# A change to a kernel

A Trainium2 kernel in raw Bass. Each change is traced through the code before it is run; then its result is given, and at the end why.

## The inputs

From the reference program:

~~~python
D_MODEL = 1024
BATCH = 1
SEQ = 512
DEPTH = 2
NORM_EPS = 1e-6
N_BUCKETS = 32
MAX_DISTANCE = 128
N_ATTN_HEADS = 8
SSM_HEADS = 8
SSM_HEAD_DIM = 64
SSM_D_INNER = SSM_HEADS * SSM_HEAD_DIM
SSM_GROUPS = 2
SSM_STATE = 128
SSM_CONV = 4
SSM_CHUNK = 128
SSM_CONV_CH = SSM_D_INNER + 2 * SSM_GROUPS * SSM_STATE
DSA_HEADS = N_ATTN_HEADS
DSA_HEAD_DIM = 64
IDX_HEADS = 4
IDX_DIM = 64
DSA_TOPK = 256
DSA_Q_BLOCK = 128
EVEN_SPLITS = (SSM_D_INNER, SSM_CONV_CH, SSM_HEADS, DSA_HEADS * DSA_HEAD_DIM, DSA_HEAD_DIM, DSA_HEAD_DIM, IDX_HEADS * IDX_DIM, IDX_DIM, IDX_HEADS)
EVEN_COLS = sum(EVEN_SPLITS)
EVEN_MIX = SSM_D_INNER + DSA_HEADS * DSA_HEAD_DIM
NSA_HEADS = N_ATTN_HEADS
NSA_KV_GROUPS = 2
NSA_HEAD_DIM = 128
NSA_KV_DIM = NSA_KV_GROUPS * NSA_HEAD_DIM
CMP_BLOCK = 32
CMP_STRIDE = 16
SEL_BLOCK = 64
SEL_TOPN = 16
WINDOW = 512
NSA_Q_BLOCK = 32
ODD_SPLITS = (NSA_HEADS * NSA_HEAD_DIM,) + (NSA_KV_DIM,) * 6 + (3 * NSA_HEADS,)
ODD_COLS = sum(ODD_SPLITS)
~~~

The reference program's inputs, by name, type and shape:

~~~text
x: float32 [1, 512, 1024]
rel_bias: float32 [32, 8]
attn_norm: float32 [2, 1024]
ffn_norm: float32 [2, 1024]
even_w_in: float32 [1, 1024, 2508]
even_conv_w: float32 [1, 4, 1024]
even_conv_b: float32 [1, 1024]
even_dt_bias: float32 [1, 8]
even_a_log: float32 [1, 8]
even_d_skip: float32 [1, 8]
even_ssm_norm: float32 [1, 512]
even_q_norm: float32 [1, 64]
even_k_norm: float32 [1, 64]
even_w_out: float32 [1, 1024, 1024]
odd_w_in: float32 [1, 1024, 2584]
odd_q_norm: float32 [1, 128]
odd_kc_norm: float32 [1, 128]
odd_ks_norm: float32 [1, 128]
odd_kw_norm: float32 [1, 128]
odd_cmp_pos_k: float32 [1, 32, 128]
odd_cmp_pos_v: float32 [1, 32, 128]
odd_cmp_k_w1: float32 [1, 4096, 128]
odd_cmp_k_w2: float32 [1, 128, 128]
odd_cmp_v_w1: float32 [1, 4096, 128]
odd_cmp_v_w2: float32 [1, 128, 128]
odd_w_out: float32 [1, 1024, 1024]
moe_router_group: float32 [2, 1024, 4]
moe_router_expert: float32 [2, 4, 1024, 8]
moe_w_gate: float32 [2, 32, 1024, 512]
moe_w_up: float32 [2, 32, 1024, 512]
moe_w_down: float32 [2, 32, 512, 1024]
~~~

## The kernel

This version passes the check below. Parts that the changes do not touch are left out, as marked.

~~~python
from contextlib import ExitStack, contextmanager
import numpy as np
import concourse.bass as bass
from concourse import mybir
F32 = mybir.dt.float32
BF16 = mybir.dt.bfloat16
I32 = mybir.dt.int32
ALU = mybir.AluOpType
ACT = mybir.ActivationFunctionType
AX = mybir.AxisListType
P = 128
SEQ, DM = 512, 1024
NT = SEQ // P
KD = DM // P
EPS = 1e-6
NEG = -1e30
CLAMP = 1e20
TAKEN = -3e38
NB, HEADS = 32, 8
BIAS_W = 2 * SEQ
TW = SEQ + P * (NT - 1)
SH, SD, SN, SG = 8, 64, 128, 2
# ... lines 23 to 40 left out
OG, OD = 2, 128
# ... lines 42 to 49 left out
MG, EPG = 4, 8
NE = MG * EPG
FF = 512
NA = 2 * SEQ
CAP = 64
AWAY = 1000
NX = (NA - 1) // (CAP + 1)
NBLK = NE + NX
ROWS = NBLK * CAP
NR = MG + NE
FH = FF // 2
EW = 2 * KD * FF + (FF // P) * DM
RING = 3
TRIPS = NE // RING
MORE = SEQ // CAP - 1
O_RING = 0
O_X = RING * EW
O_HT = O_X + NT * DM
O_ROWS = O_HT + KD * SEQ
# ... lines 69 to 85 left out
class Chain:
    def __init__(self, eng, sem):
        self.eng, self.sem, self.n, self.term = eng, sem, 0, None
# ... lines 89 to 95 left out
    def loose(self, ins):
        self.n += 1
        ins.then_inc(self.sem, 1)
# ... lines 99 to 117 left out
def past(name):
    return COUNTS_ON[name][1] if name in COUNTS_ON else 0
# ... lines 120 to 122 left out
    def sb(self, name, shape, dt=F32):
        return self.ctx.enter_context(self.nc.sbuf_tensor(name, shape, dt))
# ... lines 125 to 129 left out
def bcast_rows(ap, n, parts=P):
    return bass.AP(ap.tensor, ap.offset, [[0, parts], [1, n]])
def split(ap, *dims):
    names = "abcd"[:len(dims)]
    return ap.rearrange(f"p ({' '.join(names)}) -> p {' '.join(names)}", **dict(zip(names, dims)))
def build(nc, ins, out):
    ctx = ExitStack()
    with ctx:
        ctx.enter_context(nc.allow_non_contiguous_dma(reason="small parameters, channels onto partitions"))
        env = Env(nc, ctx)
        sb, S = env.sb, env.s
        dram = lambda name, shape: nc.dram_tensor(name, shape, F32, kind="Internal").ap()
        arena = sb("arena", [P, ARENA])
        bank = [ctx.enter_context(nc.psum_tensor(f"bank{n}", [P, 512], F32)) for n in range(8)]
        def at(off, *dims):
            n = int(np.prod(dims))
            return split(arena[:, off:off + n], *dims) if len(dims) > 1 else arena[:, off:off + n]
        bias_row_d = dram("bias_row_d", [HEADS, BIAS_W])
        y_d = [dram(f"y_d{n}", [2 * NA, 512]) for n in range(2)]
        ident = sb("ident", [P, P])
# ... lines 150 to 154 left out
        score_base = sb("score_base", [P, SEQ])
        minus1 = sb("minus1", [P, 3])
        nhalf = sb("nhalf", [P, 36])
# ... lines 158 to 164 left out
        gain = sb("gain", [P, DM])
        ss = sb("ss", [P, NT])
        rstd = sb("rstd", [P, NT])
        def half_of(ap):
            return ap.bitcast(BF16)
        HB = DM // 2
# ... lines 171 to 186 stand in the diff
            for i in range(NT):
                x_ready(act, i)
                nc.scalar.activation(rows[:, i, :], xt[:, i, :], ACT.Square,
# ... lines 190 to 201 stand in the diff
            nc.vector.scalar_tensor_tensor(rows[:, i, :], xt[:, i, :], rstd[:, i:i + 1], gain[:], ALU.mult,
                                           ALU.mult).then_inc(S("norm_row"), 1)
# ... lines 204 to 206 left out
        def turn_pe(pe, tag, src, ready, then=None):
            for i in range(NT + 1):
# ... lines 209 to 213 left out
                for half in range(2):
                    if i >= 2:
                        pe.wait_ge(S(f"turn_out{half}"), NT * TURN[tag] + i - 1)
# ... lines 217 to 219 left out
                    mm.then_inc(S("turned"), 1)
                if then and i >= 1:
                    then(i - 1)
        def turn_evac(eng, tag, dst, i, half):
            eng.wait_ge(S("turned"), 2 * NT * TURN[tag] + 2 * i + half + 1)
            d = dst[:, 4 * half:4 * half + 4, i * P:(i + 1) * P]
            b = split(bank[(2 * i + half) % 4][:, :], 4, P)
            ins_ = nc.vector.tensor_copy(d, b) if half else nc.scalar.activation(d, b, ACT.Copy)
            ins_.then_inc(S(f"turn_out{half}"), 1)
        def turned(eng, tag):
            eng.wait_ge(S("turn_out0"), NT * (TURN[tag] + 1))
            eng.wait_ge(S("turn_out1"), NT * (TURN[tag] + 1))
        TILE_PAIRS = ((0, NT - 1), tuple(range(1, NT - 1)))
        TILES = [i for pair in TILE_PAIRS for i in pair]
        score_bank = [bank[0], bank[1], bank[6], bank[7]]
        class Attention:
# ... lines 236 to 290 left out
            def turn(self, pe, u):
                if u["n"] - 2 in self.by_n:
                    self.copied(pe, self.by_n[u["n"] - 2])
                b = bank[2 + u["n"] % 2]
                if "m" in u:
                    pe.wait_ge(self.sem("ex"), u["a"] + 1)
                    for kt, w in self.tiles(u):
                        mm = nc.tensor.transpose(b[0:w, kt * P:(kt + 1) * P],
                                                 self.p[:, u["a"] % 4, kt * P:kt * P + w], ident[:])
                else:
                    self.finished(pe, u["needs"])
                    if u["ready"]:
                        pe.wait_ge(*u["ready"])
                    for k in range(4):
                        mm = nc.tensor.transpose(b[:, k * P:(k + 1) * P], u["src"][:, k * P:(k + 1) * P], ident[:])
                mm.then_inc(self.sem("tr"), 1)
# ... lines 307 to 328 left out
            def copy_out(self, eng, u):
                eng.wait_ge(self.sem("tr"), u["n"] + 1)
                b = bank[2 + u["n"] % 2]
                if "m" in u:
                    if u["a"] - 2 >= self.base["a"]:
                        eng.wait_ge(self.sem("pv"), u["a"] - 1)
                    w, nk = min(P, u["L"]), len(self.tiles(u))
                    d, s_ = self.pT[0:w, u["a"] % 2, 0:nk, :], split(b[0:w, 0:nk * P], nk, P)
                else:
                    d, s_ = u["dst"], split(b[:, :], 4, P)
                ins_ = nc.scalar.activation(d, s_, ACT.Copy) if u["copy"] == "act" else nc.vector.tensor_copy(d, s_)
                ins_.then_inc(self.sem(f"copied_{u['copy']}"), 1)
            def act(self, act):
                for t in range(len(self.all) + 2):
                    if t >= 2 and self.all[t - 2]["copy"] == "act":
                        self.copy_out(act, self.all[t - 2])
                    if t < len(self.seq) and "m" in self.seq[t]:
# ... lines 346 to 350 left out
                        nc.scalar.activation(p, p, ACT.Exp, bias=self.negm[:, u["a"] % 4:u["a"] % 4 + 1], scale=-1.0,
                                             accum_out=self.sums[:, u["m"] % 4, u["b"]:u["b"] + 1]).then_inc(self.sem("ex"), 1)
            def dve(self, dve, link):
                N = len(self.seq)
                for t in range(N + 5):
                    if t < N and "m" in self.seq[t]:
# ... lines 357 to 361 left out
                        ins_ = nc.vector.tensor_tensor_reduce(
                            out=self.p[:, u["a"] % 4, 0:L], in0=score_bank[u["a"] % 4][:, 0:L], in1=u["bias"],
                            scale=-1.0, scalar=3e38, op0=ALU.add, op1=ALU.min, accum_out=negm)
                        if u.get("clamp"):
                            link(ins_)
                            ins_ = nc.vector.tensor_scalar(negm, negm, CLAMP, None, ALU.min)
                        ins_.then_inc(self.sem("lg"), 1)
# ... lines 369 to 378 left out
            def pool(self, pool):
                for u in self.seq:
                    if u.get("b") == self.NB - 1:
# ... lines 382 to 392 stand in the diff
            nt = f"m{L}n"
            att.scored(pe, att.after["a"] - 1)
            def project(half, i):
# ... lines 396 to 400 left out
                if n >= 4:
                    pe.wait_ge(S(f"{tag}_add"), past(f"{tag}_add") + n - 3)
                for k in range(KD):
# ... lines 404 to 464 stand in the diff
            for half in range(2):
                for i in range(NT):
                    n = half * NT + i
                    dve.wait_ge(S(f"{tag}_mm"), past(f"{tag}_mm") + n + 1)
# ... lines 469 to 504 stand in the diff
        xtok = at(e0, NT, DI)
        btok = at(e0 + NT * DI, NT, SG * SN)
# ... lines 507 to 542 left out
        relb = sb("relb", [NB + 1, HEADS])
        conv_w = sb("conv_w", [P, TAPS, CT])
        conv_b = sb("conv_b", [P, CT])
# ... lines 546 to 554 stand in the diff
        EV_CHUNKS = [[(C_IQ, EVEN_COLS - C_IQ)], [(C_XBC, 512)], [(C_XBC + 512, 512)], [(C_Z, DI)], [(C_Q, HEADS * HD)]]
        W_TOK = IH * ID + ID
# ... lines 557 to 568 left out
        def even_sp(sp):
            for i in range(NT):
                sp.dma_start(xt[:, i, :], ins["x"][0, i * P:(i + 1) * P, :]).then_inc(S("x_in"), 16)
            sp.dma_start(gain[:], bcast_rows(ins["attn_norm"][0, :], DM)).then_inc(S("gain_in"), 16)
# ... lines 573 to 577 left out
            sp.dma_start(relb[0:NB, :], ins["rel_bias"]).then_inc(S("table_in"), 16)
            sp.dma_start(table[0:NB + 1, :], ins["bucket_table"]).then_inc(S("table_in"), 16)
            load_chunk(sp, 1, EV_CHUNKS, w_in, ew, "ep", CHUNK_JOBS)
            sp.dma_start(conv_b[:], ins["even_conv_b"][0].rearrange("(c p) -> p c", p=P)).then_inc(S("par_in"), 16)
# ... lines 582 to 879 left out
        def even_pool(pool):
# ... lines 881 to 914 left out
            for c in range(CT):
                pool.wait_ge(S("taps"), TAPS * (c + 1))
                for k in range(1, TAPS):
                    ins_ = g_.tensor_tensor(xbcS[:, c, :], xbcS[:, c, :], tap[c % 2][:, k - 1, :], ALU.add)
# ... lines 919 to 939 left out
        def even_dve(dve, link):
# ... lines 941 to 974 left out
            v_.tensor_tensor(to_end[:], alast[:], acum[:], ALU.subtract).then_inc(S("acum"), 1)
# ... lines 976 to 991 left out
            def ssm_row(i):
                dve.wait_ge(S("y_rstd"), i + 1)
                for g in range(SG):
                    cs = slice(g * 256, (g + 1) * 256)
                    ins_ = v_.scalar_tensor_tensor(rows_m[:, 0, i, cs], y_t[:, cs], ssg[:, g:g + 1], ssm_gain[:, cs],
# ... lines 997 to 1059 left out
        def mix_turn(tile, half, src, dst, needs, copy, ready=None):
# ... lines 1061 to 1097 left out
        assert o0 <= O_OW and 6 * SEQ <= 2 * OG * CB * NC
        ow = [at(O_OW + n * KD * 512, KD, 512) for n in range(3)]
# ... lines 1100 to 1106 stand in the diff
        qk_gain = sb("qk_gain", [P, 4])
        posT = sb("posT", [P, 2, CB])
# ... lines 1109 to 1115 left out
        def odd_sp(sp):
            sp.wait_ge(S("m_x"), 2 * NT)
            for n, name in enumerate(("odd_cmp_k_w1", "odd_cmp_v_w1")):
                sp.dma_start(cw1[n], ins[name][0].rearrange("(r d) h -> d r h", d=OD)).then_inc(S(f"cw1_in{n}"), 16)
            for n, name in enumerate(("odd_q_norm", "odd_ks_norm", "odd_kw_norm", "odd_kc_norm")):
                sp.dma_start(qk_gain[:, n:n + 1], ins[name][0].rearrange("(p c) -> p c", c=1)).then_inc(S("opar_in"), 16)
            for n, name in enumerate(("odd_cmp_pos_k", "odd_cmp_pos_v")):
                sp.dma_start(posT[:, n, :], ins[name][0].rearrange("r d -> d r")).then_inc(S("opar_in"), 16)
            for n, name in enumerate(("odd_cmp_k_w2", "odd_cmp_v_w2")):
                sp.dma_start(cw2[:, n, :], ins[name][0]).then_inc(S("opar_in"), 16)
# ... lines 1126 to 1130 left out
            sp.dma_start(o_wo[1], ins["odd_w_out"][0, :, 512:1024].rearrange("(k p) c -> p k c", p=P)).then_inc(S("oo_w1"), 16)
# ... lines 1132 to 1282 left out
        def odd_dve(dve, link):
            v_ = nc.vector
            norm_turns(dve, "n2")
            for i in range(NT):
                dve.wait_ge(S("op_ev"), past("op_ev") + K_K + i + 1)
                for q in range(2):
                    k_ = krows[:, q, i, :]
                    link(v_.tensor_tensor(ojunk, k_, k_, ALU.mult))
                    ins_ = v_.tensor_reduce(oss[:, i, HEADS + 2 * q:HEADS + 2 * q + 2], split(ojunk, OG, OD), AX.X, ALU.add)
# ... lines 1292 to 1339 left out
        def odd_weigh(a, pool, u):
# ... lines 1341 to 1343 left out
            nc.gpsimd.tensor_tensor(c_, c_, minus1[:], ALU.pow).then_inc(S("recip"), 1)
# ... lines 1345 to 1364 left out
        odd_att = Attention("oa", O_ORDER, odd_branches,
                            {**{18 + n: [odd_turn(TILES[n // 2], n % 2)] for n in range(4)},
                             26: [odd_turn(TILES[2], 0)], 27: [odd_turn(TILES[3], 0)],
# ... lines 1368 to 1390 stand in the diff
        oh_g = at(r0, NT, MG); r0 += NT * MG
        es = at(r0, NT, EPG); r0 += NT * EPG
        oh_e = at(r0, 2, NT, EPG); r0 += 2 * NT * EPG
# ... lines 1394 to 1425 stand in the diff
        def down_weights(sp, t, layer, e, u):
            src = ins["moe_w_down"][layer, bass.ds(e, 1)].rearrange("e (h p j) d -> p (e h) (j d)", h=2, j=2)
            sp.dma_start(wd[u].rearrange("p (h j) d -> p h (j d)", h=2), src).then_inc(S(f"{t}_wd{u}"), 16)
        def weights(sp, t, layer, e, u):
            for h in range(2):
                half_weights(sp, t, layer, e, u, h)
            down_weights(sp, t, layer, e, u)
# ... lines 1433 to 1445 stand in the diff
        def turn_rows():
            for j in range(4):
                mm = nc.tensor.transpose(bank[0][:, j * P:(j + 1) * P], xe[:, j::4], ident[:])
# ... lines 1449 to 1482 left out
        def ones_for(dve, t, c, e):
            dve.wait_ge(S(f"{t}_picked"), c + 1)
            pick_ones(e).then_inc(S(f"{t}_ones"), 1)
# ... lines 1486 to 1491 left out
        def picked(pe, t, c):
            pick_begin(pe, t, c)
            pick_end(pe, t, c)
# ... lines 1495 to 1512 left out
        def down(pe, t, c, cu, u):
# ... lines 1514 to 1535 left out
        def per_expert(eng, L, body, first=None):
# ... lines 1537 to 1549 left out
        def fence(eng, t, L):
            eng.wait_ge(S(f"{t}_yfree"), NE * (L + 1) + RING)
        def further(eng, t, layer, body, first=None, last=None, none=None):
            eng.wait_ge(S("m_routed"), past("m_routed") + layer + 1)
# ... lines 1554 to 1572 left out
            eng.nop()
        def moe_sp(sp, L, mixed, prev_norm, att):
# ... lines 1575 to 1580 stand in the diff
                             ins["moe_router_expert"][L, g].rearrange("(k p) e -> p k e", p=P)).then_inc(S(f"{t}_rw"), 16)
            att.done(sp)
# ... lines 1583 to 1591 stand in the diff
                sp.wait_ge(S(f"{t}_gu"), c + 1 + L * NE)
# ... lines 1593 to 1599 stand in the diff
                next_weights(u, u)
            with sp.Fori(1, TRIPS - 1) as it:
                for u in range(RING):
# ... lines 1603 to 1607 left out
            def body(j):
                sp.wait_ge(S(f"{x}_step"), j * X_STEPS + 1)
                e = sp.value_load(more_i[0:1, bass.ds(j + 1, 1)], min_val=0, max_val=NE - 1)
# ... lines 1611 to 1617 stand in the diff
            pe.sem_inc(S(f"{x}_step"), 1)
            if L == 0:
                pe.sem_inc(S(f"{t}_dn"), 1)
                pe.sem_inc(S(f"{t}_hturn"), 1)
                pe.sem_inc(S(f"{t}_xturn"), 1)
                pe.sem_inc(S(f"{t}_picked"), 1)
            pe.wait_ge(S(f"{t}_oh"), past("m_oh") + L + 1)
            for i in range(NT):
                for j in range(i + 1):
                    mm = nc.tensor.matmul(bank[5][:, i * NE:(i + 1) * NE], (tri_strict if j == i else onesb)[:], oh_sum[:, j, :],
                                          start=(j == 0), stop=(j == i))
# ... lines 1629 to 1638 stand in the diff
                for n in range(2 * NT):
                    mm = nc.tensor.matmul(bank[5][:, 0:NE], flat(is_slot[:, n]), named[:, n, :],
                                          start=(n == 0), stop=(n == 2 * NT - 1))
                mm.then_inc(S(f"{t}_slots"), 1)
            def body(e, c, cu, u, after):
# ... lines 1644 to 1649 left out
                if after >= 2:
                    pick_begin(pe, t, c + 2)
# ... lines 1652 to 1657 stand in the diff
                x_step(pe, x, j, X_ONES)
                pick_rows()
# ... lines 1660 to 1676 left out
        def moe_act(act, L):
            t, x = "m", f"mx{L}"
            if L == 0:
                act.sem_inc(S(f"{t}_xT"), 1)
# ... lines 1681 to 1692 stand in the diff
                    rows_out(act, t, c + 1)
                if after >= 1:
# ... lines 1695 to 1700 stand in the diff
                x_step(act, x, j, X_SLOTS)
                copy_picked().then_inc(S(f"{x}_step"), 1)
# ... lines 1703 to 1707 left out
                nc.scalar.activation(yb[:, 0, :], bank[3][:, :], ACT.Copy).then_inc(S(f"{x}_step"), 1)
            further(act, t, L, more, last=lambda n: wait_apart(act, (S(f"{x}_step"), n * X_STEPS + 1)),
                    none=lambda: fence(act, t, L))
            for i in range(NT):
# ... lines 1712 to 1718 stand in the diff
                scatter_y(t, L, e % RING, e)
                pool.wait_ge(S(f"{t}_yout"), 16 * (L * NE + e + 1))
                pool.sem_inc(S(f"{t}_yfree"), 1)
            def more(j):
                x_step(pool, x, j, X_COPIED)
                pool.sem_inc(S(f"{x}_copied"), 1)
                scatter_y(x, L, 0, NE)
                pool.wait_ge(S(f"{x}_yout"), 16 * (j + 1))
                pool.sem_inc(S(f"{x}_step"), 1)
            further(pool, t, L, more)
        def moe_dve(dve, L, link):
            t, x = "m", f"mx{L}"
            v_ = nc.vector
# ... lines 1732 to 1739 stand in the diff
            def first_max(vals, n, mx, onehot):
                link(v_.tensor_reduce(mx.unsqueeze(2), vals, AX.X, ALU.max))
                link(v_.tensor_tensor(eqs[:, :, 0:n], vals, bc(mx, n), ALU.is_equal))
                link(v_.scalar_tensor_tensor(cand[:, :, 0:n], eqs[:, :, 0:n], -100.0,
                                             iota32[:, 0:n].unsqueeze(1).broadcast_to((P, NT, n)), ALU.mult, ALU.add))
# ... lines 1745 to 1777 stand in the diff
            link(v_.tensor_reduce(xn.unsqueeze(2), cmp_, AX.X, ALU.add))
# ... lines 1779 to 1784 stand in the diff
                    split(prod.rearrange("p a b -> p (a b)"), 2, NT, NE)[:, k], oh[:, k], place, ALU.mult))
            link(v_.tensor_reduce(pos.unsqueeze(2), prod, AX.X, ALU.add))
# ... lines 1787 to 1796 left out
            for r in range(2):
                ins_ = v_.tensor_tensor(is_slot[:, :, r, :], pos.unsqueeze(2).broadcast_to((P, 2 * NT, CAP)),
# ... lines 1799 to 1804 stand in the diff
            link(v_.tensor_tensor(cmpx, xend.unsqueeze(1).broadcast_to((P, NX, NE)), iota32[:, 0:NX].unsqueeze(2).broadcast_to((P, NX, NE)), ALU.is_le))
            link(v_.tensor_reduce(more_f[:, 1:].unsqueeze(2), cmpx, AX.X, ALU.add))
            link(v_.tensor_copy(more_f[:, 0:1], xend[:, NE - 1:NE]))
            link(v_.tensor_scalar(more_i[:], more_f, float(NE - 1), None, ALU.min))
            dve.sem_inc(S(f"{t}_routed"), 1)
# ... lines 1810 to 1816 left out
            def more(j):
# ... lines 1818 to 1824 left out
                v_.tensor_tensor(pick, x_slot[:, 0:NT, 0, :], x_slot[:, NT:, 0, :], ALU.add).then_inc(S(f"{x}_step"), 1)
# ... lines 1826 to 1899 left out
~~~

## The check

Each version is built for the chip and then run in the instruction-level simulator with its race detector on. The run must end, and the outputs must be finite and agree with the reference within bounds. A version can fail by a data race, a semaphore race, a deadlock, NaN or inf, wrong values, a read of memory that it has not written, or a refusal by the build. The simulator fills memory that was never written with NaN and refuses most reads of bytes that still belong to an earlier tile.

## Change 1, to the kernel above

~~~diff
--- before.py
+++ after.py
@@ -171,16 +171,17 @@
         spare = [at(O_HT + n * HB, HB) for n in range(8)]
         parts = [[half_of(spare[n]) for n in range(4)],
                  [half_of(spare[4 + n]) for n in range(4)],
-                 [half_of(score_base[:]), half_of(at(O_ROWS, HB)), half_of(gain[:, 0:HB]), half_of(gain[:, HB:DM])]]
+                 [half_of(score_base[:]), half_of(at(O_ROWS, HB)), half_of(at(O_ROWS + HB, HB)), half_of(gain[:, HB:DM])]]
         mT = at(2 * EW + 2 * KD * FF, KD, SEQ)
-        O_ROUTE = 2 * EW + KD * FF
-        rT = at(O_ROUTE, SEQ)
+        O_ROUTE = 3 * EW - DM
+        gcol = sb("gcol", [P, KD])
+        ss1 = sb("ss1", [P, NT])
         router_w = [sb(f"router_w{n}", [P, KD, NR]) for n in range(2)]
         xt = at(O_X, NT, DM)
         hT = at(O_HT, KD, SEQ)
         rows = at(O_ROWS, NT, DM)
         NORM = {"n0": 0, "m0n": 1, "n2": 2, "m1n": 3}
-        TURN = {"n0": 0, "m0n": 1, "n2": 2, "m1n": 3}
+        TURN = {"n0": 0, "n2": 1}
         def rows_ready(eng, tag, tiles):
             eng.wait_ge(S("norm_row"), NT * NORM[tag] + tiles)
         def norm_act(act, tag, x_ready):
@@ -190,12 +191,28 @@
                                      accum_out=ss[:, i:i + 1]).then_inc(S("norm_sq"), 1)
         def norm_pool(pool, tag):
             for i in range(NT):
-                n = NT * NORM[tag] + i + 1
+                n = NT * TURN[tag] + i + 1
                 pool.wait_ge(S("norm_sq"), n)
                 s_ = ss[:, i:i + 1]
                 nc.gpsimd.tensor_scalar(s_, s_, 1.0 / DM, EPS, ALU.mult, ALU.add).then_inc(S("norm_ms"), 1)
                 pool.wait_ge(S("norm_ms"), n)
                 nc.gpsimd.tensor_tensor(rstd[:, i:i + 1], s_, nhalf[:, 0:1], ALU.pow).then_inc(S("norm_rstd"), 1)
+        def mix_pool(pool, L):
+            pool.wait_ge(S("m_rw"), past("m_rw") + 16 * 6 * (L + 1))
+            nc.gpsimd.tensor_tensor(router_w[L][:], router_w[L][:], gcol[:].unsqueeze(2).broadcast_to((P, KD, NR)),
+                                    ALU.mult).then_inc(S("m_rws"), 1)
+            for i in range(NT):
+                pool.wait_ge(S("mix_sq"), NT * (2 * L + 1) + i + 1)
+                s_, n = ss[:, i:i + 1], 2 * (NT * L + i)
+                nc.gpsimd.tensor_tensor(s_, s_, ss1[:, i:i + 1], ALU.add).then_inc(S("mix_ms"), 1)
+                pool.wait_ge(S("mix_ms"), n + 1)
+                nc.gpsimd.tensor_scalar(s_, s_, 1.0 / DM, EPS, ALU.mult, ALU.add).then_inc(S("mix_ms"), 1)
+                pool.wait_ge(S("mix_ms"), n + 2)
+                nc.gpsimd.tensor_tensor(rstd[:, i:i + 1], s_, nhalf[:, 0:1], ALU.pow).then_inc(S("norm_rstd"), 1)
+                if i == 1:
+                    low_part(pool, nc.gpsimd, L, 0)
+            low_part(pool, nc.gpsimd, L, 1)
+            low_part(pool, nc.gpsimd, L, 2)
         def norm_row(dve, tag, i):
             dve.wait_ge(S("norm_rstd"), NT * NORM[tag] + i + 1)
             dve.wait_ge(S("gain_in"), 16 * (NORM[tag] + 1))
@@ -382,11 +399,15 @@
                         pool.wait_ge(self.sem("ex"), u["a"] + 1)
                         self.finished(pool, u["m"] - 4)
                         self.weigh(self, pool, u).then_inc(self.sem("coef"), 1)
-        def route_out(i, n):
-            b, c = (bank[5], 0) if i == NT - 1 else (bank[3], i * P)
-            return b[0:NR, c:c + n * P]
-        def mix_turn_bank(i, half):
-            return bank[(2 * i + half) % 3]
+        MIX_TURNS = [(i, half) for half in range(2) for i in range(NT)]
+        MIX_LAST = 2 * NT - 1
+        def mix_turn_bank(n, k=0):
+            return bank[(n + (n == MIX_LAST and k >= 2)) % 3]
+        def mix_turned(eng, L, n):
+            if n % 2 == 0 or n == MIX_LAST:
+                eng.wait_ge(S("mix_out0"), (NT + 1) * L + (n + 1) // 2 + 1)
+            if n % 2:
+                eng.wait_ge(S("mix_out1"), NT * L + n // 2 + 1)
         def mix_bank(n):
             return bank[4 + (n + 2) % 4]
         def outproj_pe(pe, att, tag, mixT, wo, L):
@@ -404,61 +425,72 @@
                     mm = nc.tensor.matmul(mix_bank(n)[:, :], mixT[:, k, i * P:(i + 1) * P], wo[half][:, k, :],
                                           start=(k == 0), stop=(k == KD - 1))
                 mm.then_inc(S(f"{tag}_mm"), 1)
-            def turn(i):
-                rows_ready(pe, nt, i + 1)
-                for half in range(2):
-                    if 2 * i + half >= 3:
-                        pe.wait_ge(S(f"turn_out{1 - half}"), NT * TURN[nt] + (2 * i + half - 3) // 2 + 1)
-                    for k in range(4):
-                        mm = nc.tensor.transpose(mix_turn_bank(i, half)[:, k * P:(k + 1) * P],
-                                                 rows[:, i, (4 * half + k) * P:(4 * half + k + 1) * P], ident[:])
-                    mm.then_inc(S("turned"), 1)
-            def route(i):
-                if i == 0:
-                    pe.wait_ge(S("m_rw"), past("m_rw") + 16 * 5 * (L + 1))
-                for half in range(2):
-                    pe.wait_ge(S(f"turn_out{half}"), NT * TURN[nt] + i + 1)
-                for k in range(KD):
-                    mm = nc.tensor.matmul(route_out(i, 1), router_w[L][:, k, :], mT[:, k, i * P:(i + 1) * P],
-                                          start=(k == 0), stop=(k == KD - 1))
-                if i >= NT - 2:
+            def turn(n):
+                i, half = MIX_TURNS[n]
+                pe.wait_ge(S(f"{tag}_add"), past(f"{tag}_add") + (NT + i if half else TILES.index(i)) + 1)
+                if n >= 3:
+                    mix_turned(pe, L, n - 3)
+                if n == MIX_LAST:
+                    mix_turned(pe, L, n - 2)
+                for k in range(4):
+                    mm = nc.tensor.transpose(mix_turn_bank(n, k)[:, k * P:(k + 1) * P],
+                                             xt[:, i, (4 * half + k) * P:(4 * half + k + 1) * P], ident[:])
+                    if k == 3 or (n == MIX_LAST and k == 1):
+                        mm.then_inc(S("mix_turned"), 1)
+            def route(n):
+                i, half = MIX_TURNS[n]
+                if n == 0:
+                    pe.wait_ge(S("m_rws"), L + 1)
+                mix_turned(pe, L, n)
+                for k in range(4 * half, 4 * half + 4):
+                    mm = nc.tensor.matmul(bank[3][:, i * NR:(i + 1) * NR], mT[:, k, i * P:(i + 1) * P], router_w[L][:, k, :],
+                                          start=(n == 0 and k == 0), stop=(n == MIX_LAST and k == KD - 1))
+                if n == MIX_LAST:
                     mm.then_inc(S("m_rmm"), 1)
             project(0, TILES[0])
             att.tail_turns(pe)
             for i in TILES[1:]:
                 project(0, i)
             project(1, 0)
+            turn(0)
+            turn(1)
             project(1, 1)
-            turn(0)
+            turn(2)
+            turn(3)
+            turn(4)
+            route(0)
+            route(1)
             project(1, 2)
-            turn(1)
-            route(0)
+            route(2)
+            route(3)
+            turn(5)
+            route(4)
+            turn(6)
+            route(5)
             project(1, 3)
-            turn(2)
-            route(1)
-            route(2)
-            turn(3)
-            route(3)
-            pe.wait_ge(S("m_rT"), 2 * (L + 1))
-            for i in range(NT):
-                mm = nc.tensor.transpose(bank[4][:, i * NR:(i + 1) * NR], rT[0:NR, i * P:(i + 1) * P], ident[0:NR, 0:NR])
-            mm.then_inc(S("m_lgt"), 1)
+            route(6)
+            turn(7)
+            route(7)
         def outproj_act(act, tag, L):
             nt = f"m{L}n"
-            for i in range(NT):
-                act.wait_ge(S(f"{tag}_add"), past(f"{tag}_add") + NT + i + 1)
-                nc.scalar.activation(rows[:, i, :], xt[:, i, :], ACT.Square,
-                                     accum_out=ss[:, i:i + 1]).then_inc(S("norm_sq"), 1)
-                if i >= 1:
-                    mix_turn_out(act, nt, i - 1, 0)
+            def squares(half, i, n):
+                act.wait_ge(S(f"{tag}_add"), past(f"{tag}_add") + n + 1)
+                cs = slice(half * 512, (half + 1) * 512)
+                nc.scalar.activation(rows[:, i, cs], xt[:, i, cs], ACT.Square,
+                                     accum_out=(ss, ss1)[half][:, i:i + 1]).then_inc(S("mix_sq"), 1)
+            def high_part(i):
                 rows_ready(act, nt, i + 1)
                 nc.scalar.activation(parts[0][i], rows[:, i, :], ACT.Copy).then_inc(S("m_hi"), 1)
+            for n, i in enumerate(TILES):
+                squares(0, i, n)
+            for i in range(NT):
+                squares(1, i, NT + i)
+                mix_turn_out(act, True, L, 2 * i if i < NT - 1 else MIX_LAST)
                 if i >= 1:
                     middle_part(act, L, i - 1)
-            mix_turn_out(act, nt, NT - 1, 0)
-            for n, cols in enumerate((slice(0, 3 * P), slice(3 * P, 4 * P))):
-                act.wait_ge(S("m_rmm"), past("m_rmm") + 2 * L + n + 1)
-                nc.scalar.activation(rT[0:NR, cols], route_out(3 * n, 3 - 2 * n), ACT.Copy).then_inc(S("m_rT"), 1)
+                high_part(i)
+                if i == NT - 2:
+                    mix_turn_out(act, True, L, 2 * (NT - 1))
             middle_part(act, L, NT - 1)
         def outproj_dve(dve, tag, L):
             nt = f"m{L}n"
@@ -469,36 +501,32 @@
                     xs = xt[:, i if half else TILES[i], half * 512:(half + 1) * 512]
                     nc.vector.tensor_tensor(xs, xs, mix_bank(n)[:, :], ALU.add).then_inc(S(f"{tag}_add"), 1)
                     if half == 1:
-                        if i >= 1:
-                            mix_turn_out(dve, nt, i - 1, 1)
-                        norm_row(dve, nt, i)
+                        mix_turn_out(dve, False, L, 2 * i + 1)
                         if i >= 1:
                             rest_part(dve, L, i - 1)
-                        if i == NT - 2:
-                            low_part(dve, L, 0)
-                            low_part(dve, L, 1)
-            mix_turn_out(dve, nt, NT - 1, 1)
-            low_part(dve, L, 2)
-            rest_part(dve, L, NT - 1)
-        def mix_turn_out(eng, nt, i, half):
-            eng.wait_ge(S("turned"), 2 * NT * TURN[nt] + 2 * i + half + 1)
-            d = mT[:, 4 * half:4 * half + 4, i * P:(i + 1) * P]
-            b = split(mix_turn_bank(i, half)[:, :], 4, P)
-            ins_ = nc.vector.tensor_copy(d, b) if half else nc.scalar.activation(d, b, ACT.Copy)
-            ins_.then_inc(S(f"turn_out{half}"), 1)
+                        if i < NT - 1:
+                            norm_row(dve, nt, i)
+        def mix_turn_out(eng, act, L, n):
+            eng.wait_ge(S("mix_turned"), (2 * NT + 1) * L + n + 1 + (n == MIX_LAST and not act))
+            i, half = MIX_TURNS[n]
+            ks = (slice(0, 2) if act else slice(2, 4)) if n == MIX_LAST else slice(0, 4)
+            d = mT[:, 4 * half + ks.start:4 * half + ks.stop, i * P:(i + 1) * P]
+            b = split(mix_turn_bank(n, ks.start)[:, :], 4, P)[:, ks, :]
+            ins_ = nc.scalar.activation(d, b, ACT.Copy) if act else nc.vector.tensor_copy(d, b)
+            ins_.then_inc(S("mix_out0" if act else "mix_out1"), 1)
         def rest_part(dve, L, i):
             dve.wait_ge(S("m_hi"), NT * L + i + 1)
             nc.vector.tensor_tensor(rows[:, i, :], rows[:, i, :], parts[0][i], ALU.subtract).then_inc(S("m_rest"), 1)
         def middle_part(act, L, i):
             act.wait_ge(S("m_rest"), NT * L + i + 1)
             nc.scalar.activation(parts[1][i], rows[:, i, :], ACT.Copy).then_inc(S("m_mid"), 1)
-        def low_part(dve, L, i):
-            dve.wait_ge(S("m_mid"), NT * L + i + 1)
-            if i == 1:
-                dve.wait_ge(S("m_lo"), NT * L + 1)
-            if i >= 2:
-                dve.wait_ge(S("norm_row"), NT * (NORM[f"m{L}n"] + 1))
-            nc.vector.tensor_tensor(parts[2][i], rows[:, i, :], parts[1][i], ALU.subtract).then_inc(S("m_lo"), 1)
+        def low_part(eng, e_, L, i):
+            eng.wait_ge(S("m_mid"), NT * L + i + 1)
+            if i in (1, 2):
+                eng.wait_ge(S("m_lo"), (NT - 1) * L + 1)
+            if i == NT - 1:
+                eng.wait_ge(S("norm_row"), NT * (NORM[f"m{L}n"] + 1))
+            e_.tensor_tensor(parts[2][i], rows[:, i, :], parts[1][i], ALU.subtract).then_inc(S("m_lo" if i < NT - 1 else "m_lo3"), 1)
         e0 = O_RING
         T = at(e0, HEADS, TW); e0 += HEADS * TW
         xbcT = at(e0, CT, SEQ + TAPS - 1)
@@ -546,9 +574,8 @@
         dt_bias = sb("dt_bias", [P, SH]); a_log = sb("a_log", [P, SH]); d_skip = sb("d_skip", [P, SH])
         head_gain = sb("head_gain", [P, 2])
         m8 = sb("m8", [P, 8])
-        dt = sb("dt", [P, NT, SH]); dt_e = sb("dt_e", [P, NT, SH]); dA = sb("dA", [P, NT, SH])
-        acum = sb("acum", [P, NT, SH]); eac = sb("eac", [P, NT, SH])
-        alast = sb("alast", [P, NT, SH]); cdecay = sb("cdecay", [P, NT, SH]); to_end = sb("to_end", [P, NT, SH])
+        per_step = sb("per_step", [P, 8 * NT * SH])
+        dt, dt_e, dA, acum, eac, alast, cdecay, to_end = (split(per_step[:, n * NT * SH:(n + 1) * NT * SH], NT, SH) for n in range(8))
         ssq = sb("ssq", [P, NT, HEADS + 1])
         ssg = sb("ssg", [P, 2])
         w_in = ins["even_w_in"][0]
@@ -1100,7 +1127,7 @@
         cw1 = [at(0, CB, OD), at(HEADS * TW, CB, OD)]
         o_wo = [hT, ow[0]]
         o_mixT = at(O_OW + KD * 512, KD, SEQ)
-        gl = sb("gl", [P, NT, 3, HEADS])
+        gl = split(per_step[:, 0:NT * 3 * HEADS], NT, 3, HEADS)
         gT = rows[:, NT - 1, 512:DM]
         gates = sb("gates", [P, NT, HEADS, 3])
         oss = sb("oss", [P, NT, HEADS + 4])
@@ -1368,23 +1395,25 @@
                              "tail": [odd_turn(i, 1) for i in TILES[2:]]},
                             o_work, odd_weigh, odd_finish, before=even_att)
         weight = sb("weight", [P, 2, NT])
+        r_rows = sb("r_rows", [P, 5 * NE])
         more_i = sb("more_i", [P, 1 + NX], I32)
         dest_f = sb("dest_f", [P, 2 * NT])
         blk_rows = sb("blk_rows", [P, CAP])
-        m0 = O_ROWS + HB
+        m0 = O_ROWS + 2 * HB
         pick = split(half_of(at(m0, NT * CAP // 2)), NT, CAP); m0 += NT * CAP // 2
-        xe = at(m0, 512); m0 += 512
+        place = at(m0, NT, NE); m0 += NT * NE
+        xe = gain[:, 0:512]
         xeT = at(m0, 4, P); m0 += 512
         hidT = at(m0, 2, P); m0 += 256
         act_g = at(m0, FH); m0 += FH
         hid = at(m0, FH); m0 += FH
+        O_YB = m0
         yb = at(m0, RING, 512); m0 += RING * 512
-        place = at(m0, NT, NE); m0 += NT * NE
         assert m0 <= O_ROWS + NT * DM
         y_rows = at(O_HT, 2, NT, DM)
         wgu = [at(u * EW, 2, KD, FF) for u in range(RING)]
         wd = [at(u * EW + 2 * KD * FF, FF // P, DM) for u in range(RING)]
-        r0 = O_ROUTE + SEQ
+        r0 = O_ROUTE
         lgt = at(r0, NT, NR); r0 += NT * NR
         cand = at(r0, NT, EPG); r0 += NT * EPG
         eqs = at(r0, NT, EPG); r0 += NT * EPG
@@ -1394,32 +1423,26 @@
         prod = at(r0, 2 * NT, NE); r0 += 2 * NT * NE
         oh = at(r0, 2, NT, NE); r0 += 2 * NT * NE
         oh_sum = split(arena[:, r0:r0 + NT * NE // 2].bitcast(BF16), NT, NE); r0 += NT * NE // 2
-        load = at(r0, NE); r0 += NE
-        xn = at(r0, NE); r0 += NE
-        xend = at(r0, NE); r0 += NE
-        xrow = at(r0, NE); r0 += NE
-        cmp_ = at(r0, NE, MORE); r0 += NE * MORE
-        cmpx = at(r0, NX, NE); r0 += NX * NE
         more_f = at(r0, 1 + NX); r0 += 1 + NX
         small = at(r0, 12, NT); r0 += 12 * NT
         pos = at(r0, 2 * NT); r0 += 2 * NT
         base = at(r0, 2 * NT); r0 += 2 * NT
         xbase = at(r0, 2 * NT); r0 += 2 * NT
         over = at(r0, 2 * NT); r0 += 2 * NT
-        onesr = at(r0, NE); r0 += NE
-        is_slot = at(r0, 2 * NT, 2, CAP); r0 += 2 * NT * P
+        assert r0 <= O_ROUTE + DM
+        load, xn, xend, xrow, onesr = (split(r_rows[:], 5, NE)[:, n] for n in range(5))
+        row_f, no_row = prod[:, 0], prod[:, 1]
+        r0 = O_YB
+        is_slot = at(r0, 2 * NT, 2, CAP)
+        cmpx = at(r0, NX, NE); r0 += 2 * NT * P
         named = at(r0, 2 * NT, NE); r0 += 2 * NT * NE
-        row_f = at(r0, NE); r0 += NE
-        no_row = at(r0, NE); r0 += NE
+        cmp_ = at(r0, NE, MORE); r0 += NE * MORE
+        assert r0 <= O_YB + RING * 512
         x_slot = at(EW, 2 * NT, 2, CAP)
         x_row_f, x_no_row = at(EW + 1024, 1), at(EW + 1025, 1)
-        assert r0 <= O_ROUTE + KD * FF
         def one_half(sp, t, layer, e, u, n, h):
             src = ins[("moe_w_gate", "moe_w_up")[n]][layer, bass.ds(e, 1), h * 512:(h + 1) * 512].rearrange("e (p j) f -> p e (j f)", j=4)
             sp.dma_start(wgu[u][:, n, 4 * h:4 * h + 4].rearrange("p (e j) f -> p e (j f)", e=1), src).then_inc(S(f"{t}_{('wgu', 'wgv')[h]}{u}"), 16)
-        def one_weight(sp, t, layer, e, u, n):
-            for h in range(2):
-                one_half(sp, t, layer, e, u, n, h)
         def half_weights(sp, t, layer, e, u, h):
             for n in range(2):
                 one_half(sp, t, layer, e, u, n, h)
@@ -1433,13 +1456,15 @@
         def pick_ones(e):
             return nc.vector.tensor_tensor(pick, place[:, :, bass.ds(e, 1)].broadcast_to((P, NT, CAP)),
                                            slots[:].unsqueeze(1).broadcast_to((P, NT, CAP)), ALU.is_equal)
+        def pick_tile(part, i):
+            for h in range(2):
+                mm = nc.tensor.matmul(bank[4][h * CAP:(h + 1) * CAP, :], pick[:, i, :], parts[part][i][:, h * 512:(h + 1) * 512],
+                                      start=(part == 0 and i == 0), stop=(part == 2 and i == NT - 1))
+            return mm
         def pick_rows(passes=range(3)):
             for part in passes:
                 for i in range(NT):
-                    for h in range(2):
-                        mm = nc.tensor.matmul(bank[4][h * CAP:(h + 1) * CAP, :], pick[:, i, :],
-                                              parts[part][i][:, h * 512:(h + 1) * 512],
-                                              start=(part == 0 and i == 0), stop=(part == 2 and i == NT - 1))
+                    mm = pick_tile(part, i)
             return mm
         def copy_picked():
             return nc.scalar.activation(xe, bank[4][:, :], ACT.Copy)
@@ -1575,6 +1600,9 @@
             t, x = "m", f"mx{L}"
             rows_ready(sp, prev_norm, NT)
             sp.dma_start(gain[:], bcast_rows(ins["ffn_norm"][L, :], DM)).then_inc(S("gain_in"), 16)
+            if L:
+                sp.wait_ge(S("m_rws"), L)
+            sp.dma_start(gcol[:], ins["ffn_norm"][L].rearrange("(k p) -> p k", p=P)).then_inc(S(f"{t}_rw"), 16)
             sp.dma_start(router_w[L][:, :, 0:MG], ins["moe_router_group"][L].rearrange("(k p) g -> p k g", p=P)).then_inc(S(f"{t}_rw"), 16)
             for g in range(MG):
                 sp.dma_start(router_w[L][:, :, MG + g * EPG:MG + (g + 1) * EPG],
@@ -1583,9 +1611,12 @@
             for u in range(2):
                 weights(sp, t, L, u, u)
             sp.wait_ge(S(f"{mixed}_add"), past(f"{mixed}_add") + 2 * NT)
-            one_weight(sp, t, L, 2, 2, 0)
-            sp.wait_ge(S("m_rmm"), past("m_rmm") + 2 * (L + 1))
-            down_weights(sp, t, L, 2, 2)
+            for h in range(2):
+                half_weights(sp, t, L, 2, 2, h)
+            sp.wait_ge(S("m_rmm"), past("m_rmm") + L + 1)
+            down = ins["moe_w_down"][L, 2].rearrange("(h p j) d -> h p j d", h=2, j=2)
+            sp.dma_start(wd[2][:, 0:2, :], down[0]).then_inc(S(f"{t}_wd2"), 16)
+            sp.dma_start(wd[2][:, 2, :], down[1][:, 0]).then_inc(S("m_wdq"), 16)
             def next_weights(c, u):
                 sp.wait_ge(S(f"{t}_guh"), c + 1 + L * NE)
                 half_weights(sp, t, L, c + RING, u, 0)
@@ -1593,7 +1624,7 @@
                 half_weights(sp, t, L, c + RING, u, 1)
                 if u == 0 and isinstance(c, int) and c == 0:
                     sp.wait_ge(S(f"{t}_routed"), past("m_routed") + L + 1)
-                    one_weight(sp, t, L, 2, 2, 1)
+                    sp.dma_start(wd[2][:, 3, :], down[1][:, 1]).then_inc(S("m_wdq"), 16)
                 sp.wait_ge(S(f"{t}_dn"), c + 2 + L * NE)
                 down_weights(sp, t, L, c + RING, u)
             for u in range(RING):
@@ -1611,7 +1642,7 @@
                 weights(sp, x, L, e, 0)
             further(sp, t, L, body, last=lambda n: wait_apart(sp, (S(f"{x}_step"), n * X_STEPS + 1)))
             if L == 0:
-                sp.wait_ge(S(f"{t}_picked"), NE + 1)
+                sp.wait_ge(S(f"{t}_xturn"), NE + 1)
                 sp.dma_start(gain[:], bcast_rows(ins["attn_norm"][1, :], DM)).then_inc(S("gain_in"), 16)
         def moe_pe(pe, L):
             t, x = "m", f"mx{L}"
@@ -1629,10 +1660,18 @@
             for j in range(NT):
                 mm = nc.tensor.matmul(bank[6][:, 0:NE], onesb[:], oh_sum[:, j, :], start=(j == 0), stop=(j == NT - 1))
             mm.then_inc(S(f"{t}_cnt"), 1)
-            pe.wait_ge(S(f"{t}_hi"), NT * (L + 1))
-            pe.wait_ge(S(f"{t}_mid"), NT * (L + 1))
-            pe.wait_ge(S(f"{t}_lo"), NT * (L + 1))
-            picked(pe, t, L * NE)
+            pe.wait_ge(S(f"{t}_ones"), L * NE + 1)
+            pe.wait_ge(S(f"{t}_rows"), L * NE + 1)
+            for part in range(3):
+                for i in range(NT):
+                    if part < 2:
+                        pe.wait_ge(S(("m_hi", "m_mid")[part]), NT * L + i + 1)
+                    elif i < NT - 1:
+                        pe.wait_ge(S("m_lo"), (NT - 1) * L + i + 1)
+                    else:
+                        pe.wait_ge(S("m_lo3"), L + 1)
+                    mm = pick_tile(part, i)
+            mm.then_inc(S(f"{t}_picked"), 1)
             x_turn(pe, t, L * NE)
             def slot_names():
                 pe.wait_ge(S(f"{t}_named"), L + 1)
@@ -1652,6 +1691,8 @@
                 hid_turn(pe, t, c)
                 if after >= 2:
                     pick_end(pe, t, c + 2)
+                if isinstance(c, int) and c == L * NE + 2:
+                    pe.wait_ge(S("m_wdq"), 32 * (L + 1))
                 down(pe, t, c, cu, u)
             per_expert(pe, L, body)
             def more(j):
@@ -1681,12 +1722,11 @@
                 act.sem_inc(S(f"{t}_y"), 1)
                 act.sem_inc(S(f"{t}_rows"), 1)
                 act.sem_inc(S(f"{t}_yfree"), RING)
-            act.wait_ge(S(f"{t}_d"), 2 * L + 1)
-            nc.scalar.activation(small[:, 0:4, :], small[:, 0:4, :], ACT.Exp).then_inc(S(f"{t}_exp"), 1)
-            act.wait_ge(S(f"{t}_d"), 2 * L + 2)
-            nc.scalar.activation(small[:, 8, :], small[:, 8, :], ACT.Exp).then_inc(S(f"{t}_exp"), 1)
             rows_out(act, t, L * NE)
             x_out(act, t, L * NE)
+            act.wait_ge(S(f"{t}_d"), L + 1)
+            nc.scalar.activation(small[:, 0:4, :], small[:, 0:4, :], ACT.Exp)
+            nc.scalar.activation(small[:, 8, :], small[:, 8, :], ACT.Exp).then_inc(S(f"{t}_exp"), 1)
             def body(e, c, cu, u, after):
                 silu(act, t, c)
                 if isinstance(c, int) and c == L * NE:
@@ -1695,6 +1735,8 @@
                     x_out(act, t, c + 1)
                 if after >= 2:
                     rows_out(act, t, c + 2)
+                if isinstance(c, int) and c == L * NE:
+                    act.wait_ge(S(f"{t}_routed"), past("m_routed") + L + 1)
                 y_out(act, t, c, u)
             per_expert(act, L, body)
             def more(j):
@@ -1712,7 +1754,7 @@
                 act.dma_start(y_rows[:, :, i, :], y_d[L].rearrange("(t k h) c -> t k (h c)", k=2, h=2)[i * P:(i + 1) * P]).then_inc(S(f"{t}_yin{i}"), 16)
         def moe_pool(pool, L):
             t, x = "m", f"mx{L}"
-            norm_pool(pool, f"m{L}n")
+            mix_pool(pool, L)
             pool.wait_ge(S(f"{t}_slot_rows"), L + 1)
             for e in range(NE):
                 pool.wait_ge(S(f"{t}_y"), L * NE + e + 2)
@@ -1732,8 +1774,9 @@
             if L == 0:
                 dve.sem_inc(S(f"{t}_hid"), 1)
                 dve.sem_inc(S(f"{t}_hT"), 1)
-            dve.wait_ge(S("m_lgt"), L + 1)
-            link(v_.tensor_copy(lgt, split(bank[4][:, 0:NT * NR], NT, NR)))
+            dve.wait_ge(S("norm_rstd"), NT * (NORM[f"m{L}n"] + 1))
+            dve.wait_ge(S("m_rmm"), past("m_rmm") + L + 1)
+            link(v_.tensor_tensor(lgt, split(bank[3][:, 0:NT * NR], NT, NR), rstd[:].unsqueeze(2).broadcast_to((P, NT, NR)), ALU.mult))
             gl_, el_ = lgt[:, :, 0:MG], lgt[:, :, MG:].rearrange("p i (g e) -> p i g e", g=MG)
             def bc(ap, n):
                 return ap.unsqueeze(2).broadcast_to((P, NT, n))
@@ -1745,33 +1788,31 @@
                 link(v_.tensor_reduce(small[:, 11, :].unsqueeze(2), cand[:, :, 0:n], AX.X, ALU.min))
                 link(v_.tensor_tensor(onehot, cand[:, :, 0:n], bc(small[:, 11, :], n), ALU.is_equal))
             first_max(gl_, MG, small[:, 4, :], oh_g)
-            v_.tensor_tensor(small[:, 0:4, :].rearrange("p g i -> p i g"), gl_, bc(small[:, 4, :], MG), ALU.subtract).then_inc(S(f"{t}_d"), 1)
             pg = prod[:, 0:NT, :].rearrange("p i (e g) -> p i e g", g=MG)
             link(v_.tensor_tensor(pg, el_.rearrange("p i g e -> p i e g"), oh_g.unsqueeze(2).broadcast_to((P, NT, EPG, MG)), ALU.mult))
             link(v_.tensor_reduce(es.unsqueeze(3), pg, AX.X, ALU.add))
             first_max(es, EPG, small[:, 5, :], oh_e[:, 0])
             link(v_.scalar_tensor_tensor(es, oh_e[:, 0], NEG, es, ALU.mult, ALU.add))
             first_max(es, EPG, small[:, 6, :], oh_e[:, 1])
-            v_.tensor_tensor(small[:, 8, :], small[:, 6, :], small[:, 5, :], ALU.subtract).then_inc(S(f"{t}_d"), 1)
-            for k in range(2):
-                ins_ = v_.tensor_tensor(oh[:, k].rearrange("p i (g e) -> p i g e", g=MG), oh_g.unsqueeze(3).broadcast_to((P, NT, MG, EPG)),
-                                        oh_e[:, k].unsqueeze(2).broadcast_to((P, NT, MG, EPG)), ALU.mult)
-                link(ins_)
-            v_.tensor_tensor(oh_sum, oh[:, 0], oh[:, 1], ALU.add).then_inc(S(f"{t}_oh"), 1)
-            low_part(dve, L, NT - 1)
+            by_expert = lambda ap: ap.unsqueeze(2).broadcast_to((P, NT, MG, EPG))
+            by_group = oh_g.unsqueeze(3).broadcast_to((P, NT, MG, EPG))
+            link(v_.tensor_tensor(es, oh_e[:, 0], oh_e[:, 1], ALU.add))
+            v_.tensor_tensor(oh_sum.rearrange("p i (g e) -> p i g e", g=MG), by_group, by_expert(es), ALU.mult).then_inc(S(f"{t}_oh"), 1)
+            norm_row(dve, f"m{L}n", NT - 1)
             dve.wait_ge(S(f"{t}_oh"), past("m_oh") + L + 1)
-            dve.wait_ge(S("m_lo"), NT * (L + 1))
+            dve.wait_ge(S("m_lo"), (NT - 1) * L + 2)
             dve.wait_ge(S(f"{t}_cnt"), past("m_cnt") + L + 1)
             link(v_.scalar_tensor_tensor(place, oh_sum, -float(AWAY), split(bank[5][:, 0:NT * NE], NT, NE), ALU.mult, ALU.add))
-            for e in range(2):
-                ones_for(dve, t, L * NE + e, e)
-            dve.wait_ge(S(f"{t}_exp"), 2 * L + 1)
-            link(v_.tensor_reduce(small[:, 7, :].unsqueeze(2), small[:, 0:4, :].rearrange("p g i -> p i g"), AX.X, ALU.add))
-            dve.wait_ge(S(f"{t}_exp"), 2 * L + 2)
-            link(v_.tensor_scalar(small[:, 9, :], small[:, 8, :], 1.0, None, ALU.add))
-            link(v_.tensor_tensor(small[:, 9, :], small[:, 9, :], small[:, 7, :], ALU.mult))
-            link(v_.reciprocal(weight[:, 0, :], small[:, 9, :]))
-            link(v_.tensor_tensor(weight[:, 1, :], weight[:, 0, :], small[:, 8, :], ALU.mult))
+            ones_for(dve, t, L * NE, 0)
+            rest_part(dve, L, NT - 1)
+            link.loose(v_.tensor_tensor(small[:, 0:4, :].rearrange("p g i -> p i g"), gl_, bc(small[:, 4, :], MG), ALU.subtract))
+            link(v_.tensor_tensor(small[:, 8, :], small[:, 6, :], small[:, 5, :], ALU.subtract))
+            dve.sem_inc(S(f"{t}_d"), 1)
+            for k in range(2):
+                link.loose(v_.tensor_tensor(oh[:, k].rearrange("p i (g e) -> p i g e", g=MG), by_group, by_expert(oh_e[:, k]), ALU.mult))
+            low_part(dve, nc.vector, L, NT - 1)
+            dve.wait_ge(S("m_lo"), (NT - 1) * (L + 1))
+            dve.wait_ge(S("m_lo3"), L + 1)
             link.loose(v_.memset(onesr, 1.0))
             link(v_.tensor_copy(load, bank[6][:, 0:NE]))
             link(v_.tensor_tensor(cmp_, load.unsqueeze(2).broadcast_to((P, NE, MORE)), more_at[:].unsqueeze(1).broadcast_to((P, NE, MORE)), ALU.is_gt))
@@ -1779,6 +1820,7 @@
             link(v_.tensor_tensor_scan(xend, onesr, xn, 0.0, ALU.mult, ALU.add))
             link(v_.tensor_tensor(xrow, xend, xn, ALU.subtract))
             link(v_.tensor_scalar(xrow, xrow, float(CAP), float(CAP * NE - CAP + AWAY), ALU.mult, ALU.add))
+            ones_for(dve, t, L * NE + 1, 1)
             ohf = oh.rearrange("p k i e -> p (k i) e")
             for k in range(2):
                 (link if k else link.loose)(v_.tensor_tensor(
@@ -1799,6 +1841,12 @@
                                         slots[:].unsqueeze(1).broadcast_to((P, 2 * NT, CAP)), ALU.is_equal)
                 if r:
                     ins_.then_inc(S(f"{t}_named"), 1)
+            dve.wait_ge(S(f"{t}_exp"), L + 1)
+            link(v_.tensor_reduce(small[:, 7, :].unsqueeze(2), small[:, 0:4, :].rearrange("p g i -> p i g"), AX.X, ALU.add))
+            link(v_.tensor_scalar(small[:, 9, :], small[:, 8, :], 1.0, None, ALU.add))
+            link(v_.tensor_tensor(small[:, 9, :], small[:, 9, :], small[:, 7, :], ALU.mult))
+            link(v_.reciprocal(weight[:, 0, :], small[:, 9, :]))
+            link(v_.tensor_tensor(weight[:, 1, :], weight[:, 0, :], small[:, 8, :], ALU.mult))
             rows_of_slots(dve, link, slot_row[:, 0:NE], bank[5][:, 0:NE], row_f, no_row,
                           (S(f"{t}_slots"), L + 1)).then_inc(S(f"{t}_slot_rows"), 1)
             dve.wait_ge(S(f"{t}_slot_rows"), L + 1)
~~~

### Trace

1. The diff in order.
 - parts[2][2] moves to `at(O_ROWS + HB, HB)`; O_ROUTE becomes 3*EW-DM; gcol and ss1 are new; TURN keeps n0 and n2.
 - norm_pool counts by TURN. mix_pool is new (m_rws, mix_sq, mix_ms, norm_rstd, low parts 0 to 2).
 - The out-projection transposes xt instead of the normed rows (banks 0 to 2, mix_turned, mix_out0/1). It routes into bank 3, token-major.
 - ACT squares by halves; DVE copies odd turns; low_part takes an engine, with m_lo and m_lo3.
 - per_step packs eight tensors, and gl aliases it.
 - xe moves to gain[:, 0:512]; place, is_slot, cmpx, named and cmp_ move into rows; r_rows is new.
 - SP loads wgu[2] earlier and splits wd[2], with m_wdq.
 - The first pick waits part by part, exp moves later, and logits are scaled by rstd.

2. Norm counters. norm_sq and norm_ms now come only from n0 and n2, four each, so `NT * TURN[tag] + i + 1` gives 1..4 and 5..8. norm_rstd still advances four per norm in NORM order. mix_sq advances eight per layer; `NT * (2 * L + 1) + i + 1` is 5..8, then 13..16. mix_ms is 8L+2i+1 and +2. These agree.

3. Router scaling. m_rw gets gcol, group and four expert DMAs: 16*6 per layer, all required together. gcol's second load waits `S("m_rws"), L`, so the layer 0 read is over. gcol uses "(k p) -> p k", like router_w. Scaling by gain before and rstd after the matmul equals the normed product.

4. Turn counters. MIX_TURNS gives n=0..3 half 0 and n=4..7 half 1. ACT copies 0, 2, 4, 6, then part of 7: mix_out0 five per layer. mix_turned asks 1, 2, 3, 4 and 5 for these. DVE copies 1, 3, 5, 7: mix_out1 1..4. PE increments mix_turned nine times; ACT asks 8 for n=7 and DVE 9. Turn 7 uses bank 1 for k<2 and bank 2 for k>=2. Their last users were n=4 and n=5, waited for by `mix_turned(pe, L, n - 3)` and `n - 2`.

5. Can these wait in a ring?
 - PE after project(1,1): turn(3) needs ACT's copy 0, which follows squares(1,0), add 5. Turn(4) needs DVE's copy 1, made right after add 5.
 - DVE at i=1 does rest_part(0), needing m_hi 1, from norm_row(0), from pool's first rstd.
 - Pool stops at low_part(0) after i=1, needing m_mid 1 from ACT's i=1 trip. That needs rest_part(0), which depends on no later rstd.
 - project(1,3) follows turn(6) and route(5), needing copies 3, 4 and 5, all made without tile 3.
 - Tile 3: m_rmm needs ACT copies 6 and 7a, both before `high_part(3)`. norm_row(3) in moe_dve then releases high_part(3), rest_part(3), middle_part(3), low_part(3). No ring.

6. Does route accumulate properly? All four tiles share bank 3 at columns i*36, and only n=0,k=0 has start. The Trainium skill's PSUM page says a start clears the written bits of the whole bank in the quadrants, and a later matmul overwrites where the bit is clear and adds where it is set. A single start issued first serves four column groups. DVE reads after m_rmm.

7. Early squares. squares(0, 0) writes rows[:, 0, 0:512] after add 1, while tail turns may still run. The sources of those turns are left out; the printed tail list is `odd_turn(i, 1) for i in TILES[2:]`, half 1 of tiles 1 and 2, so tile 0's half is no longer needed. squares(0, 3) needs add 2, from project(0,3), which PE issues after tail_turns; MATMULs complete in program order by the TensorE page. Even if rows is the mix buffer, its tile 0 half 0 fed project(0,0) already.

8. Low parts. low_part 1 and 2 write rows 0 after `(NT - 1) * L + 1`, when low_part 0 has read it; middle_part(0) preceded that. low_part 3 writes gain's upper half after all four norm_row. m_lo is three per layer in pool's order; m_lo3 comes from DVE.

9. Rows layout. Pick 128 + place 128 + xeT 512 + hidT 256 = 1024, exactly rows tile 1. Then act_g and hid take 512 and yb 1536: 4096 in all, so the assert holds. place and pick are written after m_lo >= 3L+2, so tile 1's last reader is done. cmp_ and is_slot (tiles 2 and 3) follow the waits for m_lo 3(L+1) and m_lo3. is_slot 1024 + named 256 + cmp_ 224 = 1504, within 1536. cmpx (480) reuses is_slot only after rows_of_slots waited for m_slots. ACT's first yb write waits `m_routed`, which follows the last cmpx read.

10. Could that ACT wait deadlock? The named matrices and weights precede routed; DVE's exp wait needs ACT only up to Exp, which sits before the expert loop. The d increment precedes ones_for(1), and ACT's rows_out and x_out ahead of it need only pick 0 and low parts. It closes.

11. Two Exps, one increment. The first Exp has no increment, but ACT is strict FIFO on the skill's PSUM page, and DVE waits for the later one.

12. xe in gain. ACT's first xe write follows picked, which needs m_lo3, which needs all norm_row, so gain's readers are done. At layer 0's end SP waits `m_xturn` NE+1 (with the initial increment, all 32 turns), and `further` with its last-step wait covers extra experts.

13. Route region and wd[2]. Sizes: 144+32+32+16+32+64+256+256+64+16+48+32 = 992, under 1024. It lies on mT's k=6,7, dead at m_rmm, on which lgt waits. SP loads wd[2][:, 0:3] after m_rmm and slice 3 after m_routed. Expert 2's down waits m_wdq 32(L+1), both DMAs in full. `down[1][:, 1]` is h=1,j=1, slice 3, as in down_weights. row_f and no_row reuse prod after pos; lines 1787 to 1796, between, are left out.

14. oh_sum. (oh_e0+oh_e1) times oh_g equals the old sum. oh is formed later by loose links, before ohf; the links between wait out the chain. gl over dt, dt_e and dA is written in the odd layer, after layer 0's MoE. SBUF growth is about 300 bytes, and six more semaphore names net; the totals cannot be formed here.

15. No fault emerged. The riskiest new access is is_slot and cmpx sharing yb; `act.wait_ge(S(f"{t}_routed"), past("m_routed") + L + 1)` closes it. The residue is unseen code: the semaphore sharing table and tail sources. The forecast is a pass.

Verdict before the run: it passes the check (chance of passing: 80 in 100).

### Result

The version passed the check. It also gave the right result on a Trainium2 chip.

## Why change 1 passed

A near version failed with a semaphore race:

~~~text
SemaphoreRace: DVE (I-7554) increments semaphore 196:m_lo from 3 to 4 and is not ordered after PE (I-1628)'s wait for it >= 3, which can be met by Pool (I-6079) (incremented it to 3) and also by this update: on hardware the wait may pass after either.
~~~

From that version to this one:

~~~diff
--- before.py
+++ after.py
@@ -524,8 +524,8 @@
             eng.wait_ge(S("m_mid"), NT * L + i + 1)
             if i in (1, 2):
-                eng.wait_ge(S("m_lo"), NT * L + 1)
+                eng.wait_ge(S("m_lo"), (NT - 1) * L + 1)
             if i == NT - 1:
                 eng.wait_ge(S("norm_row"), NT * (NORM[f"m{L}n"] + 1))
-            e_.tensor_tensor(parts[2][i], rows[:, i, :], parts[1][i], ALU.subtract).then_inc(S("m_lo"), 1)
+            e_.tensor_tensor(parts[2][i], rows[:, i, :], parts[1][i], ALU.subtract).then_inc(S("m_lo" if i < NT - 1 else "m_lo3"), 1)
         e0 = O_RING
         T = at(e0, HEADS, TW); e0 += HEADS * TW
@@ -1663,7 +1663,12 @@
             pe.wait_ge(S(f"{t}_ones"), L * NE + 1)
             pe.wait_ge(S(f"{t}_rows"), L * NE + 1)
-            for part, made in enumerate(("m_hi", "m_mid", "m_lo")):
+            for part in range(3):
                 for i in range(NT):
-                    pe.wait_ge(S(made), NT * L + (i + 1 if part < 2 else max(i + 1, NT - 1)))
+                    if part < 2:
+                        pe.wait_ge(S(("m_hi", "m_mid")[part]), NT * L + i + 1)
+                    elif i < NT - 1:
+                        pe.wait_ge(S("m_lo"), (NT - 1) * L + i + 1)
+                    else:
+                        pe.wait_ge(S("m_lo3"), L + 1)
                     mm = pick_tile(part, i)
             mm.then_inc(S(f"{t}_picked"), 1)
@@ -1796,5 +1801,5 @@
             norm_row(dve, f"m{L}n", NT - 1)
             dve.wait_ge(S(f"{t}_oh"), past("m_oh") + L + 1)
-            dve.wait_ge(S("m_lo"), NT * L + 2)
+            dve.wait_ge(S("m_lo"), (NT - 1) * L + 2)
             dve.wait_ge(S(f"{t}_cnt"), past("m_cnt") + L + 1)
             link(v_.scalar_tensor_tensor(place, oh_sum, -float(AWAY), split(bank[5][:, 0:NT * NE], NT, NE), ALU.mult, ALU.add))
@@ -1807,5 +1812,6 @@
                 link.loose(v_.tensor_tensor(oh[:, k].rearrange("p i (g e) -> p i g e", g=MG), by_group, by_expert(oh_e[:, k]), ALU.mult))
             low_part(dve, nc.vector, L, NT - 1)
-            dve.wait_ge(S("m_lo"), NT * (L + 1))
+            dve.wait_ge(S("m_lo"), (NT - 1) * (L + 1))
+            dve.wait_ge(S("m_lo3"), L + 1)
             link.loose(v_.memset(onesr, 1.0))
             link(v_.tensor_copy(load, bank[6][:, 0:NE]))
~~~

The easiest place to break was the completion count of the low parts that the first pick reads: `low_part` now runs on Pool for tiles 0 to 2 and on DVE for tile 3. The line that keeps it right is `.then_inc(S("m_lo" if i < NT - 1 else "m_lo3"), 1)`, with PE's separate wait on `m_lo3`.

In the near version both engines incremented `m_lo`, and PE waited with `max(i + 1, NT - 1)`, that is for 3 at i = 0 to 2 of layer 0. The message names that wait, Pool's increment to 3 (I-6079) and DVE's from 3 to 4 (I-7554). Nothing orders DVE's increment after PE's wait or after Pool's third increment: the printed waits before DVE's `low_part` ask `m_lo` only for `NT * L + 2`, and `low_part` itself adds `m_mid` and `norm_row`. DVE could therefore even supply the third count before Pool has written `parts[2][2]`, so PE could read it early (not run).

The rule comes from the message: an increment that a `>=` wait did not count, but that could help to meet it, must be ordered after the wait or after the increments that the wait counted. Here `m_lo` has Pool alone, three per layer, and `m_lo3` DVE alone, one per layer. In the kernel before the change, DVE made all four `m_lo` increments, which protected it.

The trace in hindsight. The forecast was right. Step 8 holds the deciding fact, "m_lo is three per layer in pool's order; m_lo3 comes from DVE", but never asks what one shared semaphore would allow; step 15 instead ranks the `yb` overlap as riskiest.

Step 5 is false in "copies 3, 4 and 5, all made without tile 3": `MIX_TURNS[3]` is (3, 0), so copy 3 is tile 3's first half. What holds is that none needs `project(1,3)`; `project(0,3)` was issued earlier, so no ring forms. Step 1 is also wrong that `place` moves into rows: it was already there, after `yb`, and only moves within them.

Step 7 rests partly on left-out tail-turn sources, and step 13 leaves lines between `pos` and `row_f` open. The pass settles those for this run, as well as the SBUF and semaphore totals left open in step 14.

To carry over. When part of a loop's work moves to a second engine, check every semaphore both would increment: a wait for a count must not be reachable through an update that it does not count and that is ordered neither after the wait nor after the increments it counts, so, for example, order that update or give each engine its own semaphore, and recount every wait.
